# A change to a kernel

A Trainium2 kernel in raw Bass. Each change is traced through the code before it is run; then its result is given, and at the end why.

## The inputs

From the reference program:

~~~python
D_MODEL = 1024
BATCH = 1
SEQ = 256
DEPTH = 2
ROPE_THETA = 10000.0
NORM_EPS = 1e-6
Q_BLOCK = 128
MOBA_HEADS = 8
MOBA_HEAD_DIM = 64
MOBA_BLOCK = 256
MOBA_TOPK = 3
MOBA_Q_CHUNK = 32
DIFF_HEADS = 4
DIFF_HEAD_DIM = 64
DIFF_V_DIM = 2 * DIFF_HEAD_DIM
MOBA_W = MOBA_HEADS * MOBA_HEAD_DIM
DIFF_QK_W = DIFF_HEADS * 2 * DIFF_HEAD_DIM
DIFF_V_W = DIFF_HEADS * DIFF_V_DIM
EVEN_IN = 3 * MOBA_W + 2 * DIFF_QK_W + DIFF_V_W
EVEN_MIX = MOBA_W + DIFF_V_W
EVEN_SPLITS = (MOBA_W, 2 * MOBA_W, 3 * MOBA_W, 3 * MOBA_W + DIFF_QK_W, 3 * MOBA_W + 2 * DIFF_QK_W)
MLA_HEADS = 16
MLA_Q_RANK = 256
MLA_KV_RANK = 128
MLA_NOPE = 64
MLA_ROPE = 32
MLA_V = 64
ODD_IN = MLA_Q_RANK + MLA_KV_RANK + MLA_ROPE
ODD_MIX = MLA_HEADS * MLA_V
N_GROUPS = 4
EXPERTS_PER_GROUP = 8
N_EXPERTS = N_GROUPS * EXPERTS_PER_GROUP
EXPERT_TOPK = 2
EXPERT_FF = 256
N_EVEN = (DEPTH + 1) // 2
N_ODD = DEPTH // 2
kernel_name = "hybrid_moba_diffattn_mla_hiermoe"
_drawn_inputs = setup_inputs
def setup_inputs(seed: int = 0) -> dict:
    key = jax.random.key(seed)
    ks = jax.random.split(key, 32)
    D = D_MODEL
    def nrm(k, shape, scale):
        return jax.random.normal(k, shape, jnp.float32) * scale
    return {
        "x": nrm(ks[0], (BATCH, SEQ, D), 1.0),
        "attn_norm": 1.0 + nrm(ks[1], (DEPTH, D), 0.02),
        "ev_w_in": nrm(ks[2], (N_EVEN, D, EVEN_IN), D ** -0.5),
        "ev_lambda_q1": nrm(ks[3], (N_EVEN, DIFF_HEAD_DIM), 0.1),
        "ev_lambda_k1": nrm(ks[4], (N_EVEN, DIFF_HEAD_DIM), 0.1),
        "ev_lambda_q2": nrm(ks[5], (N_EVEN, DIFF_HEAD_DIM), 0.1),
        "ev_lambda_k2": nrm(ks[6], (N_EVEN, DIFF_HEAD_DIM), 0.1),
        "ev_subln": 1.0 + nrm(ks[7], (N_EVEN, DIFF_V_DIM), 0.02),
        "ev_w_out": nrm(ks[8], (N_EVEN, EVEN_MIX, D), EVEN_MIX ** -0.5),
        "od_w_in": nrm(ks[9], (N_ODD, D, ODD_IN), D ** -0.5),
        "od_q_norm": 1.0 + nrm(ks[10], (N_ODD, MLA_Q_RANK), 0.02),
        "od_kv_norm": 1.0 + nrm(ks[11], (N_ODD, MLA_KV_RANK), 0.02),
        "od_w_q_up": nrm(ks[12], (N_ODD, MLA_Q_RANK, MLA_HEADS * (MLA_NOPE + MLA_ROPE)), MLA_Q_RANK ** -0.5),
        "od_w_kv_up": nrm(ks[13], (N_ODD, MLA_KV_RANK, MLA_HEADS * (MLA_NOPE + MLA_V)), MLA_KV_RANK ** -0.5),
        "od_w_out": nrm(ks[14], (N_ODD, ODD_MIX, D), ODD_MIX ** -0.5),
        "ffn_norm": 1.0 + nrm(ks[15], (DEPTH, D), 0.02),
        "moe_w_group": nrm(ks[16], (DEPTH, D, N_GROUPS), D ** -0.5),
        "moe_b_group": nrm(ks[17], (DEPTH, N_GROUPS), 0.01),
        "moe_w_expert": nrm(ks[18], (DEPTH, D, N_EXPERTS), D ** -0.5),
        "moe_b_expert": nrm(ks[19], (DEPTH, N_EXPERTS), 0.01),
        "moe_w_gate": nrm(ks[20], (DEPTH, N_EXPERTS, D, EXPERT_FF), D ** -0.5),
        "moe_w_up": nrm(ks[21], (DEPTH, N_EXPERTS, D, EXPERT_FF), D ** -0.5),
        "moe_w_down": nrm(ks[22], (DEPTH, N_EXPERTS, EXPERT_FF, D), EXPERT_FF ** -0.5),
        "final_norm": 1.0 + nrm(ks[23], (D,), 0.02),
    }
def setup_inputs(seed=0):
    import zlib
    import numpy as np
    out = dict(_drawn_inputs(seed))
    spreads = {}
    factors = {'ev_lambda_q2': 8.0,
     'od_q_norm': 5.362,
     'od_kv_norm': 2.848,
     'moe_b_group': 3.764,
     'moe_b_expert': 3.341,
     'final_norm': 2.904}
    for name, (base, spread) in spreads.items():
        noise = np.random.default_rng([zlib.crc32(name.encode()), seed]).standard_normal(out[name].shape)
        drawn = base * np.exp(spread * noise) if base else spread * noise
        out[name] = __import__('jax').numpy.asarray(drawn.astype(out[name].dtype))
    for name, factor in factors.items():
        out[name] = (out[name] * factor).astype(out[name].dtype)
    return out
~~~

## The kernel

This version passes the check below. Parts that the changes do not touch are left out, as marked.

~~~python
import math
from contextlib import ExitStack
import concourse.bass as bass
from concourse import mybir
F32 = mybir.dt.float32
I32 = mybir.dt.int32
U32 = mybir.dt.uint32
ALU = mybir.AluOpType
ACT = mybir.ActivationFunctionType
AX = mybir.AxisListType
P = 128
EPS = 1e-6
BIG = 1e30
SLOTS = 32
LANES = 4
SLOTS_W = 5
def trunk(nc, x, attn_norm, ev_w_in, ev_lambda_q1, ev_lambda_k1, ev_lambda_q2, ev_lambda_k2, ev_subln, ev_w_out,
          od_w_in, od_q_norm, od_kv_norm, od_w_q_up, od_w_kv_up, od_w_out, ffn_norm, moe_w_group, moe_b_group,
          moe_w_expert, moe_b_expert, moe_w_gate, moe_w_up, moe_w_down, final_norm, rope_tab, out):
    _, S, D = x.shape
    T = S // P
    C = D // P
    LAYERS = attn_norm.shape[0]
    NG = moe_w_group.shape[2]
    NE = moe_w_expert.shape[2]
    EPG = NE // NG
    FF = moe_w_gate.shape[3]
    FC = FF // P
    QUARTS = NE // LANES
    HD = ev_lambda_q1.shape[1]
    HALF = HD // 2
    DV = ev_subln.shape[1]
    DH = ev_w_in.shape[2] // 512
    QR, KR = od_q_norm.shape[1], od_kv_norm.shape[1]
    ODN = od_w_in.shape[2]
    RR = ODN - QR - KR
    NH1 = 16
    QH = od_w_q_up.shape[2] // NH1
    NOPE = QH - RR
    LAM_INIT = 0.8 - 0.6 * math.exp(-0.3 * 0)
    SCALE = [HD ** -0.5, QH ** -0.5]
    assert T == 2 and C == 8 and FC == 2 and DH == 6 and QH == 96 and NE * 8 == S
    ctx = ExitStack()
    with ctx:
        def sb(name, shape, dt=F32):
            return ctx.enter_context(nc.sbuf_tensor(name, shape, dt))
        def sem(name):
            return ctx.enter_context(nc.semaphore(name))
        ps = [ctx.enter_context(nc.psum_tensor(f"ps{i}", [P, 512], F32)) for i in range(8)]
        UNIT = 2 * 2 * C * FF
        assert UNIT == LANES * FC * D
        weights = sb("weights", [P, SLOTS_W, UNIT])
        w_gu = weights[:, :, :].rearrange("p s (e k c f) -> p s e k c f", e=2, k=2, c=C)
        w_dn = weights[:, :, :].rearrange("p s (e c n) -> p s e c n", e=LANES, c=FC)
        GU_AT = [[0, 1], [3, 4]]
        DN_AT = 2
        stream_raw = [weights[:, 3, UNIT // 2 * h:UNIT // 2 * (h + 1)] for h in range(2)]
        qk_raw = weights[:, 4, :]
        kv_up_raw = weights[:, DN_AT, 0:P * NH1]
        qT0 = qk_raw[:, 0:8 * S].rearrange("p (b s) -> p b s", b=8)
# ... lines 61 to 64 left out
        hT = sb("hT", [P, C, S])
# ... lines 66 to 68 left out
        scr = sb("scr", [P, 3072])
        rot = [scr[:, 512 * i:512 * i + 512] for i in range(2)]
        tmp_cos, tmp_sin = scr[:, 1024:1536], scr[:, 1536:2048]
        prob = [scr[:, 384 * i:384 * i + 384] for i in range(4)]
        probT = [scr[:, 2048:2432], scr[:, 2432:2816], scr[:, 1536:1920]]
        junk = [scr[:, D * t:D * t + D] for t in range(T)]
        junk_late = [scr[:, 2 * D:3 * D], junk[1]]
        on = scr[:, 0:D]
        z1 = scr[:, 2048:2048 + T * ODN].rearrange("p (t n) -> p t n", t=T)
        xgT = scr[:, 0:C * P].rearrange("p (c s) -> p c s", c=C)
        ysb = scr[:, 0:D]
        hid = scr[:, 1024:1280].rearrange("p (c f) -> p c f", c=FC)
        hidT = scr[:, 1280:1536].rearrange("p (c s) -> p c s", c=FC)
        comb = scr[:, 1536:1792]
        pick = scr[:, 1792:2048].rearrange("p (t e s) -> p t e s", t=T, e=LANES)
        sil = scr[:, 1792:2048]
        pickg = scr[:, 2048:2304].rearrange("p (t e s) -> p t e s", t=T, e=LANES)
        kr_in = scr[:, 2880:3072].rearrange("p (t n) -> p t n", t=T)
        lamv = scr[:, 2816:3072].rearrange("p (k n) -> p k n", k=4)
        gain = sb("gain", [P, D])
        lat = gain
        cqT = lat[:, 0:2 * S].rearrange("p (c s) -> p c s", c=2)
# ... lines 91 to 93 left out
        ident = sb("ident", [P, P])
# ... lines 95 to 101 left out
        SMALLS = 4 + 3 + 2 * LAYERS
# ... lines 103 to 106 left out
        idx1 = sb("idx1", [P, NE])
        thr = sb("thr", [1, QUARTS, 8])
        before = sb("before", [1, QUARTS + 1, QUARTS])
# ... lines 110 to 126 left out
        ex2, den, w1, w2 = st[:, 126:128], st[:, 128:130], st[:, 130:132], st[:, 132:134]
        rt = scr[:, 1024:1024 + 6 * T * NE]
        lg, lge, routed, second = (rt[:, T * NE * k:T * NE * (k + 1)].rearrange("p (t e) -> p t e", t=T)
                                   for k in range(4))
        best = rt[:, 4 * T * NE:6 * T * NE].rearrange("p (t k e) -> p t k e", t=T, k=2)
        lgp = sb("lgp", [P, T, 8])[:, :, :]
        top = sb("top", [P, 2, T, 8])[:, :, :, :]
        where = sb("where", [P, 2, T, 8], U32)[:, :, :, :]
        lgg = sb("lgg", [P, T, NG])[:, :, :]
        other = sb("other", [P, T, NG])[:, :, :]
        pos = sb("pos", [P, T, NE])[:, :, :]
        gate = sb("gate", [P, T, NE])[:, :, :]
        exceeds = scr[0:1, 1024:1024 + 8 * QUARTS].rearrange("p (q m) -> p q m", m=8)
        cnt_ge = scr[0:1, 1408:1408 + (QUARTS + 1) * QUARTS].rearrange("p (k q) -> p k q", q=QUARTS)
        def bc(ap, shape, axis):
            for a in axis:
                ap = ap.unsqueeze(a)
            return ap.to_broadcast(shape)
        x_loaded = [sem("x0_loaded"), sem("x1_loaded")]
        smalls_loaded, w_in_first = sem("smalls_loaded"), [sem("w_in_first0"), sem("w_in_first1")]
        gcol_loaded = sem("gcol_loaded")
# ... lines 148 to 166 left out
        L2 = range(LAYERS)
# ... lines 168 to 183 left out
        q_roped, kv_evac, qrT_ready, qT_evac = sem("q_roped"), sem("kv_evac"), sem("qrT_ready"), sem("qT_evac")
        lg_ready = [sem(f"logits_ready{i}") for i in L2]
        gexp = [sem(f"group_exp{i}") for i in L2]
        eexp = [sem(f"expert_exp{i}") for i in L2]
        gmax_ready = [sem(f"group_max{i}") for i in L2]
        emax_ready = [sem(f"expert_max{i}") for i in L2]
        routed_ready = [sem(f"routed{i}") for i in L2]
        pos_ready = [sem(f"pos_ready{i}") for i in L2]
        hp_ready = [sem(f"hp_ready{i}") for i in L2]
        bounds_ready = [sem(f"bounds_ready{i}") for i in L2]
        pick_made = [sem(f"pick_made{i}") for i in L2]
        pick_ready = [sem(f"pick_ready{i}") for i in L2]
        xg_ready = [[sem(f"xg_ready{i}_{h}") for h in range(2)] for i in L2]
        xgT_a = [sem(f"xgT_act{i}") for i in L2]
        xgT_d = [sem(f"xgT_dve{i}") for i in L2]
        cT = [sem(f"comb_transposed{i}") for i in L2]
        comb_sb = [sem(f"comb_sb{i}") for i in L2]
        a_done = [sem(f"gate_up_done{i}") for i in L2]
        silu_done = [sem(f"silu_done{i}") for i in L2]
        hid_ready = [sem(f"hid_ready{i}") for i in L2]
        hidT_ready = [sem(f"hidT_ready{i}") for i in L2]
        hidT_sb = [sem(f"hidT_sb{i}") for i in L2]
        b_half = [sem(f"down_half{i}") for i in L2]
        b_done = [sem(f"down_done{i}") for i in L2]
        y_a = [sem(f"y_act{i}") for i in L2]
# ... lines 209 to 220 left out
        def value_products_at(s):
            return range(4 + 2 * s, 6 + 2 * s) if s < 2 else range(6 + s, 7 + s) if s < 10 else range(0)
# ... lines 223 to 240 left out
        NSTEP = 16
        def unit(layer, s):
            if not 0 <= s < NSTEP:
                return None
            if layer == 1 or s < 8:
                return s
            return 8 + (s - 9) // 2 if s % 2 else None
        def diff(layer, s):
            return layer == 0 and s >= 8
        def buffer_of(layer, u):
            return (u % 2, u - 1) if layer == 0 and u >= 8 else (u % 3, u - 2)
        WO_AT, WO_LOADS = [[0, 1], [1, 0]], [[3, 4], [6, 5]]
        FILL_FROM, FILLS = [12, 7], [7, 12]
        WO_BANK = [[0, 1, 6, 7], [2, 3, 6, 7]]
# ... lines 255 to 259 left out
        def jobs_of(eng, l, q):
            _, pair = nc.values_load_multi_w_load_instructions(
                bounds[0:1, l, bass.ds(q, 2)], engines=[eng.engine], min_val=0, max_val=8 * QUARTS)
            return pair
        def load_router(eng, l):
            eng.dma_start(wr[:, :, 0:NG], moe_w_group[l].rearrange("(p c) g -> p c g", c=C)).then_inc(wr_loaded, 16)
            eng.dma_start(wr[:, :, NG:], moe_w_expert[l].rearrange("(p c) g -> p c g", c=C)).then_inc(wr_loaded, 16)
        block = ctx.enter_context(nc.Block())
        @block.sync
        def _(sp):
            def load_stream(slot, dst, src):
                sp.dma_start(dst, src).then_inc(stream_loaded[slot], 16)
            def load_gu(l, q, part, parity, experts=range(2)):
                for e in experts:
                    for k, w in enumerate((gate_dram, up_dram)):
                        sp.dma_start(w_gu[:, GU_AT[parity][part], e, k].rearrange("p c f -> p (c f)"),
                                     w[l, q * LANES + 2 * part + e]).then_inc((gua_loaded, gub_loaded)[part][parity], 16)
            def load_down(l, q, parity):
                for e in range(LANES):
                    sp.dma_start(w_dn[:, DN_AT, e].rearrange("p c n -> p (c n)"), down_dram[l, q * LANES + e]
                                 ).then_inc(dn_loaded[parity], 16)
            w_in = ev_w_in[0].rearrange("(p c) n -> p c n", c=C)
            w_in_sb = [s.rearrange("p (c n) -> p c n", c=C) for s in stream_raw]
            def load_w_out(l, w, half, h):
                v = w[0].rearrange("(c p) n -> p c n", p=P)
                load_stream(h, stream_raw[h].rearrange("p (c n) -> p c n", c=C // 2), v[:, 4 * half:4 * half + 4, :])
# ... lines 286 to 310 left out
            def jobs_before(l, q):
                return sp.value_load(bounds[0:1, l, bass.ds(q, 1)], min_val=1, max_val=8 * QUARTS)
            def experts(l):
                sp.wait_ge(s_ready, NSTEP * l + NSTEP)
                load_gu(l, 1, 1, 1)
                sp.wait_ge(wo_ready, 4 * l + 4)
                load_gu(l, 1, 0, 1)
                sp.wait_ge(bounds_ready[l], 1)
                with sp.Fori(0, QUARTS // 2 - 1) as i:
                    for half in range(2):
                        q = 2 * i + 2 + half
                        before_last = jobs_before(l, q - 1)
                        sp.wait_ge(a_done[l], before_last)
                        load_gu(l, q, 0, half)
                        sp.wait_ge(b_done[l], before_last)
                        load_down(l, q - 1, 1 - half)
                        load_gu(l, q, 1, half)
                sp.wait_ge(b_done[l], jobs_before(l, QUARTS - 1))
                load_down(l, QUARTS - 1, 1)
            experts(0)
# ... lines 331 to 333 left out
            load_stream(1, stream_raw[1][:, 0:2 * QH * NH1].rearrange("p (c n) -> p c n", c=2),
                        od_w_q_up[0].rearrange("(c p) n -> p c n", p=P))
            sp.wait_ge(b_done[0], jobs_before(0, QUARTS))
            sp.dma_start(kv_up_raw, od_w_kv_up[0]).then_inc(kv_up_loaded, 16)
            load_gu(1, 0, 0, 0)
# ... lines 339 to 355 left out
        def _(pool):
            g = nc.gpsimd
            steps = [0]
            def then(ins):
                steps[0] += 1
                ins.then_inc(pool_step, 1)
                pool.wait_ge(pool_step, steps[0])
# ... lines 363 to 387 left out
            def scale_router(l):
                pool.wait_ge(wr_loaded, 32 * (l + 1))
                pool.wait_ge(early_loaded, 16 * 2)
                g.tensor_tensor(wr[:, :, :], wr[:, :, :], bc(gcol[:, 2 * l + 1, :], [P, C, NG + NE], [2]), ALU.mult
                                ).then_inc(wr_ready, 1)
            scale_router(0)
            pool.wait_ge(kr_evac, 2)
            g.tensor_copy(kT1[NOPE:QH, :, :], bc(krT[NOPE:QH, :], [RR, NH1, S], [1])).then_inc(kr_spread, 1)
            pool.wait_ge(kr_spread, 1)
            scale_router(1)
        @block.tensor
        def _(pe):
            mm, tr = nc.tensor.matmul, nc.tensor.transpose
            def keep_clock(products):
                for i in range(products):
                    mm(ps[6][:, :], ident[:, :], xs[:, 0, 0:512], start=True, stop=True)
            def transpose_x(n, t):
                if n == 0:
                    pe.wait_ge(x_loaded[t], 16)
                else:
                    pe.wait_ge(xr[n][t], 2)
                v = xs[:, t, :].rearrange("s (p c) -> s c p", c=C)
                for h in range(2):
                    for j in range(4):
                        i = tr(ps[2 * t + h][:, P * j:P * j + P], v[:, 4 * h + j, :], ident[:, :])
                    i.then_inc(xT_ready, 1)
# ... lines 414 to 445 left out
            def value_products(which):
                w = stream_raw[1].rearrange("p (c n) -> p c n", c=C)
                for k in which:
                    c, t = divmod(k, T)
                    m = mm(ps[2 + t][:, :], hT[:, c, P * t:P * t + P], w[:, c, :], start=(c == 0), stop=(c == C - 1),
                           skip_group_check=True)
                    if c == C - 1:
                        m.then_inc(z_ready, 1)
# ... lines 454 to 522 left out
            def out_product(l, t, n, c):
                w = stream_raw[WO_AT[l][c // 4]].rearrange("p (c n) -> p c n", c=4)
                return mm(ps[WO_BANK[l][2 * t + n]][:, :], oT[:, c, P * t:P * t + P],
                          w[:, c % 4, 512 * n:512 * n + 512], start=(c == 0), stop=(c == C - 1),
                          skip_group_check=True)
            def out_loaded(l, half):
                pe.wait_ge(stream_loaded[WO_AT[l][half]], 16 * WO_LOADS[l][half])
            def out_products_between(l, s):
                if s - FILL_FROM[l] in range(FILLS[l]):
                    c, n = divmod(s - FILL_FROM[l], 2)
                    if n == 0:
                        if c % 4 == 0:
                            out_loaded(l, c // 4)
                        pe.wait_ge(oT_evac, 6 * l + (4 if l == 0 else c + 1))
                    out_product(l, 0, n, c)
            def rest_of_half0(l):
                for i in range(FILLS[l], 8):
                    out_product(l, 0, i % 2, i // 2)
                pe.wait_ge(pT_evac, 12 * l + (12 if l == 0 else 16))
                for n in range(2):
                    for c in range(4):
                        out_product(l, 1, n, c)
# ... lines 545 to 564 left out
            def residual(t, n):
                mm(ps[2 * t + n][:, :], ident[:, :], xs[:, t, 512 * n:512 * n + 512], start=True, stop=False,
                   skip_group_check=True)
            def router_product(l, t):
                if t == 0:
                    pe.wait_ge(wr_ready, l + 1)
                pe.wait_ge(hT_ready, 6 * l + 4 + t + 1)
                pe.wait_ge(xT_act[l], t + 1)
                for c in range(C):
                    m = mm(ps[4 + t][:, 0:NG + NE], hT[:, c, P * t:P * t + P], wr[:, c, :],
                           start=(c == 0), stop=(c == C - 1))
                m.then_inc(lg_ready[l], 1)
            def transpose_latents(t):
                pe.wait_ge(zn_ready, t + 1)
                for c in range(2):
                    tr(ps[6][:, S * c + P * t:S * c + P * t + P], z1[:, t, P * c:P * c + P], ident[:, :])
                tr(ps[7][:, P * t:P * t + P], z1[:, t, QR:QR + KR], ident[:, :])
                tr(ps[7][0:QH, S + P * t:S + P * t + P], kr_in[:, t, :], ident[:, :]).then_inc(cT_ready, 1)
            def project1():
                pe.wait_ge(stream_loaded[0], 16 * 4)
# ... lines 585 to 632 left out
            def key_value_product(what, i, b):
                wkv = kv_up_raw.rearrange("p (h k d) -> p h k d", h=NH1, k=2)
                if what == "v":
                    t, n = divmod(i, 2)
                    m = mm(b[:, :], ckvT[:, P * t:P * t + P], wkv[:, 8 * n:8 * n + 8, 1, :], start=True, stop=True)
                else:
                    for r in range(2):
                        m = mm(b[0:NOPE, S * r:S * r + S], wkv[:, 2 * i + r, 0, :], ckvT, start=True, stop=True)
                m.then_inc(kvmm_ready, 1)
# ... lines 642 to 655 left out
            def experts(l):
                pe.wait_ge(bounds_ready[l], 1)
                pe.wait_ge(hp_ready[l], 2)
                with pe.Fori(0, QUARTS // 2) as i:
                    for half in range(2):
                        q = 2 * i + half
                        first, end = jobs_of(pe, l, q)
                        gen = 16 * LANES * (QUARTS // 2 * l + 1) + i * (16 * LANES)
                        with pe.Fori(first, end) as job:
                            pe.wait_ge(pick_ready[l], job + 1)
                            for c in range(C):
                                for t in range(T):
                                    m = mm(ps[4 + c // 4][:, P * (c % 4):P * (c % 4) + P], hp[:, t, P * c:P * c + P],
                                           pick[:, t].rearrange("p e s -> p (e s)"), start=(t == 0), stop=(t == 1))
                                if c % 4 == 3:
                                    m.then_inc(xg_ready[l][c // 4], 1)
                            for t in range(T):
                                m = tr(ps[7][:, 256 + P * t:256 + P * t + P], pickg[:, t].rearrange("p e s -> p (e s)"),
                                       ident[:, :])
                            m.then_inc(cT[l], 1)
                            pe.wait_ge(gua_loaded[half], gen)
                            pe.wait_ge(gub_loaded[half], gen)
                            pe.wait_ge(xgT_a[l], job + 1)
                            for c in range(C):
                                if c == 4:
                                    pe.wait_ge(xgT_d[l], job + 1)
                                for e in range(LANES):
                                    m = mm(ps[6][SLOTS * e:SLOTS * e + SLOTS, :], xgT[:, c, SLOTS * e:SLOTS * e + SLOTS],
                                           w_gu[:, GU_AT[half][e // 2], e % 2, :, c, :], start=(c == 0),
                                           stop=(c == C - 1))
                            m.then_inc(a_done[l], 1)
                            pe.wait_ge(hid_ready[l], job + 1)
                            for c in range(FC):
                                m = tr(ps[7][:, P * c:P * c + P], hid[:, c, :], ident[:, :])
                            m.then_inc(hidT_ready[l], 1)
                            pe.wait_ge(dn_loaded[half], gen)
                            pe.wait_ge(hidT_sb[l], job + 1)
                            for n in range(2):
                                for c in range(FC):
                                    for e in range(LANES):
                                        m = mm(ps[4 + n][SLOTS * e:SLOTS * e + SLOTS, :],
                                               hidT[:, c, SLOTS * e:SLOTS * e + SLOTS],
                                               w_dn[:, DN_AT, e, c, 512 * n:512 * n + 512], start=(c == 0),
                                               stop=(c == FC - 1))
                                m.then_inc((b_half, b_done)[n][l], 1)
                            pe.wait_ge(comb_sb[l], job + 1)
                            for n in range(2):
                                pe.wait_ge((y_a, y_d)[n][l], job + 1)
                                for t in range(T):
                                    m = mm(ps[2 * t + n][:, :], comb[:, P * t:P * t + P],
                                           ysb[:, 512 * n:512 * n + 512], start=False, stop=False,
                                           skip_group_check=True)
                                    if n == 1:
                                        m.then_inc((comb0_done, comb_done)[t][l], 1)
# ... lines 710 to 731 left out
        def _(act):
            A = nc.scalar.activation
# ... lines 734 to 747 left out
            def project0():
                for what, i in proj0:
# ... lines 750 to 754 left out
                    elif what == "T":
# ... lines 756 to 759 left out
                        if n % 3 == 0:
                            nc.scalar.copy(qT0[:, b0:b0 + 4, P * t:P * t + P], src).then_inc(qk_evac, 1)
                        else:
                            act.wait_ge(kzero, 1)
# ... lines 764 to 766 left out
            def attention(l):
                for s in range(NSTEP + 4):
# ... lines 769 to 776 left out
                    if u is not None:
                        act.wait_ge(pT_ready, 12 * l + u + 1)
                        buf, used = buffer_of(l, u)
                        if used >= 1:
                            act.wait_ge(pv_done, 12 * l + used)
                        nc.scalar.copy(probT[buf], ps[6 + u % 2][:, 0:3 * P]).then_inc(pT_evac, 1)
                    if l == 1 and s < len(late):
                        key_value_out(*late[s], ps[2 + s % 2])
# ... lines 785 to 799 left out
                    elif u is not None and u % 2:
                        act.wait_ge(pv_done, 12 * l + u + 1)
                        nc.scalar.copy(oT[:, u // 2, :], ps[u // 2 % 2][:, 0:S]).then_inc(oT_evac, 1)
            def project1():
                act.wait_ge(rstd_ready, 2 * 2 + T)
                def latents(t):
                    act.wait_ge(z1_ready, t + 1)
                    A(z1[:, t, :], ps[4 + t][:, 0:ODN], ACT.Identity, scale=rstd[:, t:t + 1]).then_inc(z1_sb, 1)
                    act.wait_ge(z1_sb, t + 1)
                    A(rot[t][:, 0:QR], z1[:, t, 0:QR], ACT.Square, accum_out=ss1[:, t, 0:1])
                    A(rot[t][:, QR:QR + KR], z1[:, t, QR:QR + KR], ACT.Square, accum_out=ss1[:, t, 1:2]
                      ).then_inc(ss1_ready, 1)
                def latent_root(t):
                    act.wait_ge(ms1_ready, t + 1)
                    A(rs1[:, t, :], ms1[:, t, :], ACT.Sqrt).then_inc(rs1_ready, 1)
                def latents_out(t):
                    act.wait_ge(cT_ready, t + 1)
                    for c in range(2):
                        A(cqT[:, c, P * t:P * t + P], ps[6][:, S * c + P * t:S * c + P * t + P], ACT.Identity,
                          scale=gq[:, c:c + 1])
                    A(ckvT[:, P * t:P * t + P], ps[7][:, P * t:P * t + P], ACT.Identity, scale=gkv[:, 0:1]
                      ).then_inc(cT_evac, 1)
                    nc.scalar.copy(krT[NOPE:QH, P * t:P * t + P], ps[7][NOPE:QH, S + P * t:S + P * t + P]
                                   ).then_inc(kr_evac, 1)
# ... lines 824 to 839 left out
            def key_value_out(what, i, b):
                act.wait_ge(kvmm_ready, kv_list.index((what, i)) + 1)
                if what == "v":
                    t, n = divmod(i, 2)
                    nc.scalar.copy(vh[:, t, 512 * n:512 * n + 512], b[:, :]).then_inc(kv_evac, 1)
                else:
                    nc.scalar.copy(kT1[0:NOPE, 2 * i:2 * i + 2, :].rearrange("p h s -> p (h s)"), b[0:NOPE, :]
                                   ).then_inc(kv_evac, 1)
            def route(l):
                act.wait_ge(gmax_ready[l], 1)
                A(lgg[:, :], lgg[:, :], ACT.Exp).then_inc(gexp[l], 1)
                act.wait_ge(emax_ready[l], 1)
                A(ex2, ex2, ACT.Exp).then_inc(eexp[l], 1)
            def experts(l):
                act.wait_ge(bounds_ready[l], 1)
                with act.Fori(0, QUARTS // 2) as i:
                    for half in range(2):
                        q = 2 * i + half
                        first, end = jobs_of(act, l, q)
                        with act.Fori(first, end) as job:
                            act.wait_ge(xg_ready[l][0], job + 1)
                            nc.scalar.copy(xgT[:, 0:4, :].rearrange("p c s -> p (c s)"), ps[4][:, :]
                                           ).then_inc(xgT_a[l], 1)
                            act.wait_ge(a_done[l], job + 1)
                            A(sil, ps[6][:, 0:FF], ACT.Silu).then_inc(silu_done[l], 1)
                            act.wait_ge(hidT_ready[l], job + 1)
                            nc.scalar.copy(hidT[:, :, :].rearrange("p c s -> p (c s)"), ps[7][:, 0:256]
                                           ).then_inc(hidT_sb[l], 1)
                            act.wait_ge(b_half[l], job + 1)
                            nc.scalar.copy(ysb[:, 0:512], ps[4][:, :]).then_inc(y_a[l], 1)
                A(spare, ones[:, 0:1], ACT.Sqrt)
                jobs = act.value_load(bounds[0:1, l, QUARTS:QUARTS + 1], min_val=1, max_val=8 * QUARTS)
                act.wait_ge(comb0_done[l], jobs)
                for n in range(2):
                    nc.scalar.copy(xs[:, 0, 512 * n:512 * n + 512], ps[n][:, :]).then_inc(xr[2 * l + 2][0], 1)
            def small(dst, src, **kw):
                act.dma_start(dst, src, **kw).then_inc(smalls_loaded, 16)
            act.dma_start(gcol[:, 0::2, :], attn_norm.rearrange("l (p c) -> p l c", c=C)).then_inc(gcol_loaded, 16)
            for dst, src in ((gcol[:, 1::2, :], ffn_norm.rearrange("l (p c) -> p l c", c=C)),
                             (rope[:, :, :], rope_tab.rearrange("(t p) f -> p t f", p=P))):
# ... lines 880 to 911 left out
        def _(dve):
            V = nc.vector
            links = [0]
            def link(ins):
                links[0] += 1
                ins.then_inc(chain, 1)
                dve.wait_ge(chain, links[0])
            def norm(n):
                if n == 0:
                    dve.wait_ge(gcol_loaded, 16)
                for t in range(T):
                    norm_tile(n, t)
# ... lines 924 to 938 left out
            def for_router(l, t):
                n = 2 * l + 1
                norm_tile(n, t)
                dve.wait_ge(rstd_ready, 2 * n + t + 1)
                if t == 0:
                    dve.wait_ge(gain_loaded, 16 * (l + 1))
                V.scalar_tensor_tensor(hp[:, t, :].rearrange("s (c p) -> s p c", c=C),
                                       xs[:, t, :].rearrange("s (p c) -> s p c", c=C), rstd[:, t:t + 1],
                                       gain[:, :].rearrange("s (p c) -> s p c", c=C), ALU.mult, ALU.mult
                                       ).then_inc(hp_ready[l], 1)
            def rotate(dst, src, cos, sin, width, h):
                a = tmp_cos[:, 0:width].rearrange("p (n k h) -> p n k h", k=2, h=h)
                b = tmp_sin[:, 0:width].rearrange("p (n k h) -> p n k h", k=2, h=h)
                V.tensor_tensor(a, src, cos, ALU.mult)
                link(V.tensor_tensor(b, src, sin, ALU.mult))
                V.tensor_tensor(dst[:, :, 0, :], a[:, :, 0, :], b[:, :, 1, :], ALU.subtract)
                return V.tensor_tensor(dst[:, :, 1, :], a[:, :, 1, :], b[:, :, 0, :], ALU.add)
            def project0():
# ... lines 957 to 962 left out
                for r, i in enumerate(rope_items):
# ... lines 964 to 977 left out
                    V.tensor_tensor(d[:, :, 0, :], a[:, :, 0, :], b[:, :, 1, :], ALU.subtract)
                    V.tensor_tensor(d[:, :, 1, :], a[:, :, 1, :], b[:, :, 0, :], ALU.add).then_inc(z_roped, 1)
            def attention(l):
                for s in range(NSTEP + 1):
                    if s < NSTEP:
# ... lines 983 to 990 left out
                        if s >= 4:
                            u4 = unit(l, s - 4)
                            dve.wait_ge(pT_ready, 12 * l + (u4 if u4 is not None else unit(l, s - 3)) + 1)
                        V.tensor_tensor_reduce(prob[k][:, 0:P], ps[4 + s % 2][:, 0:P], mask[:, P:2 * P], 1.0, -3.0 * BIG,
                                               ALU.add, ALU.max, mx[:, k, 0:1])
                        link(V.tensor_tensor_reduce(prob[k][:, P:3 * P], ps[4 + s % 2][:, P:3 * P], mask[:, 0:2 * P],
                                                    1.0, -3.0 * BIG, ALU.add, ALU.max, mx[:, k, 1:2]))
                        V.tensor_scalar(nm[:, k, :], mx[:, k, :], -SCALE[l], None, ALU.mult).then_inc(m_ready, 1)
                    if s >= 1:
                        j = s - 1
# ... lines 1001 to 1003 left out
                        if diff(l, j) and j % 2:
# ... lines 1005 to 1008 left out
                            V.scalar_tensor_tensor(prob[k0][:, P:3 * P], prob[k][:, P:3 * P], rs[:, k, 1:2],
                                                   prob[k0][:, P:3 * P], ALU.mult, ALU.add).then_inc(p_ready, 1)
                        else:
                            V.tensor_scalar(prob[k][:, 0:P], prob[k][:, 0:P], rs[:, k, 0:1], None, ALU.mult)
# ... lines 1013 to 1018 left out
            def add_residual(l):
                for t in range(T):
                    for n in range(2):
                        dve.wait_ge(wo_ready, 4 * l + 2 * t + n + 1)
                        v = xs[:, t, 512 * n:512 * n + 512]
                        V.tensor_tensor(v, v, ps[WO_BANK[l][2 * t + n]][:, :], ALU.add).then_inc(xr[2 * l + 1][t], 1)
                        if (t, n) == (1, 0):
                            for_router(l, 0)
                for_router(l, 1)
# ... lines 1028 to 1060 left out
            def route(l):
# ... lines 1062 to 1089 left out
                link(V.tensor_tensor(best, bc(idx[:, :], [P, T, 2, NE], [1, 1]), bc(where[:, 1, :, 0:2], [P, T, 2, NE], [3]),
                                     ALU.is_equal))
                V.tensor_tensor(routed, best[:, :, 0, :], best[:, :, 1, :], ALU.add).then_inc(routed_ready[l], 1)
                E3 = [P, T, NE]
                dve.wait_ge(gexp[l], 1)
# ... lines 1095 to 1104 left out
                link(V.tensor_reduce(cmax, ps[5][0:1, 2 * NE:3 * NE].rearrange("p (q e) -> p q e", e=LANES), AX.X,
                                     ALU.max))
                link(V.tensor_tensor(exceeds, bc(cmax, [1, QUARTS, 8], [2]), thr[:, :, :], ALU.is_gt))
                link(V.tensor_reduce(rnd, exceeds, AX.X, ALU.add))
                link(V.tensor_tensor(cnt_ge[:, :, :], before[:, :, :], bc(rnd, [1, QUARTS + 1, QUARTS], [1]), ALU.mult))
                with nc.allow_low_precision(reason="sums of small whole numbers"):
                    V.tensor_reduce(bounds[:, l, 0:QUARTS + 1], cnt_ge[:, :, :], AX.X, ALU.add
                                    ).then_inc(bounds_ready[l], 1)
                link(V.scalar_tensor_tensor(pos, ps[5][:, 0:2 * NE].rearrange("p (t e) -> p t e", t=T), 1.0, routed,
                                            ALU.add, ALU.mult))
            def experts(l):
                dve.wait_ge(bounds_ready[l], 1)
                with dve.Fori(0, QUARTS // 2) as i:
                    for half in range(2):
                        q = 2 * i + half
                        first, end = jobs_of(dve, l, q)
                        lanes = bass.ds(q * LANES, LANES)
                        with dve.Fori(first, end) as job:
                            for t in range(T):
                                m = V.tensor_tensor(pick[:, t], bc(idx1[:, 0:SLOTS], [P, LANES, SLOTS], [1]),
                                                    bc(pos[:, t, lanes], [P, LANES, SLOTS], [2]), ALU.is_equal)
                            m.then_inc(pick_made[l], 1)
                            dve.wait_ge(pick_made[l], job + 1)
                            for t in range(T):
                                m = V.tensor_tensor(pickg[:, t], pick[:, t], bc(gate[:, t, lanes], [P, LANES, SLOTS], [2]),
                                                    ALU.mult)
                            m.then_inc(pick_ready[l], 1)
                            V.tensor_scalar(pos[:, :, lanes], pos[:, :, lanes], -float(SLOTS), None, ALU.add)
                            dve.wait_ge(xg_ready[l][1], job + 1)
                            V.tensor_copy(xgT[:, 4:8, :].rearrange("p c s -> p (c s)"), ps[5][:, :]).then_inc(xgT_d[l], 1)
                            dve.wait_ge(cT[l], job + 1)
                            V.tensor_copy(comb, ps[7][:, 256:512]).then_inc(comb_sb[l], 1)
                            dve.wait_ge(silu_done[l], job + 1)
                            V.tensor_tensor(hid[:, :, :].rearrange("s c f -> s f c"),
                                            sil.rearrange("s (f c) -> s f c", c=FC),
                                            ps[6][:, FF:2 * FF].rearrange("s (f c) -> s f c", c=FC), ALU.mult
                                            ).then_inc(hid_ready[l], 1)
                            dve.wait_ge(b_done[l], job + 1)
                            V.tensor_copy(ysb[:, 512:1024], ps[5][:, :]).then_inc(y_d[l], 1)
                            dve.wait_ge(y_d[l], job + 1)
                jobs = dve.value_load(bounds[0:1, l, QUARTS:QUARTS + 1], min_val=1, max_val=8 * QUARTS)
                dve.wait_ge(comb_done[l], jobs)
                for n in range(2):
                    V.tensor_copy(xs[:, 1, 512 * n:512 * n + 512], ps[2 + n][:, :]).then_inc(xr[2 * l + 2][1], 1)
            link(V.memset(lgp, -BIG))
            norm(0)
            dve.wait_ge(smalls_loaded, 16 * SMALLS)
            for k in range(2):
                V.tensor_tensor_reduce(lamv[:, 2 * k, :], lamv[:, 2 * k, :], lamv[:, 2 * k + 1, :], 1.0, 0.0, ALU.mult,
                                       ALU.add, lsum[:, k:k + 1])
            V.tensor_scalar(gsub[:, :], gsub[:, :], 1.0 - LAM_INIT, None, ALU.mult).then_inc(lam_sum, 1)
            dve.wait_ge(lam_exp, 1)
            link(V.tensor_tensor(nlam, lexp[:, 1:2], lexp[:, 0:1], ALU.subtract))
# ... lines 1158 to 1166 left out
            for b in range(2):
                V.tensor_tensor(on[:, 512 * b:512 * b + 512].rearrange("p (i d) -> p i d", i=4),
                                ps[2 + b][:, :].rearrange("p (i d) -> p i d", i=4),
                                bc(rso[:, 4 * b:4 * b + 4], [P, 4, DV], [2]), ALU.mult).then_inc(on_ready, 1)
            add_residual(0)
            route(0)
# ... lines 1173 to 1185 left out
_INS = ["x", "attn_norm", "ev_w_in", "ev_lambda_q1", "ev_lambda_k1", "ev_lambda_q2", "ev_lambda_k2", "ev_subln",
# ... lines 1187 to 1189 left out
def kernel(**inputs):
# ... lines 1191 to 1194 left out
    pos = np.arange(seq, dtype=np.float32)[:, None]
# ... lines 1196 to 1203 left out
    for name in _INS:
        a = np.ascontiguousarray(inputs[name])
        arrays[f"in_{name}"] = a
        args.append(nc.dram_tensor(f"in_{name}", a.shape, mybir.dt.from_np(a.dtype), kind="ExternalInput").ap())
    arrays["rope_tab"] = tab
    args.append(nc.dram_tensor("rope_tab", tab.shape, F32, kind="ExternalInput").ap())
    args.append(nc.dram_tensor("out_y", tuple(inputs["x"].shape), F32, kind="ExternalOutput").ap())
# ... lines 1211 to 1214 left out
~~~

## The check

Each version is built for the chip and then run in the instruction-level simulator with its race detector on. The run must end, and the outputs must be finite and agree with the reference within bounds. A version can fail by a data race, a semaphore race, a deadlock, NaN or inf, wrong values, a read of memory that it has not written, or a refusal by the build. The simulator fills memory that was never written with NaN and refuses most reads of bytes that still belong to an earlier tile.

## Change 1, to the kernel above

~~~diff
--- before.py
+++ after.py
@@ -48,6 +48,7 @@
             return ctx.enter_context(nc.semaphore(name))
         ps = [ctx.enter_context(nc.psum_tensor(f"ps{i}", [P, 512], F32)) for i in range(8)]
         UNIT = 2 * 2 * C * FF
+        MAX_ROUNDS = S // SLOTS
         assert UNIT == LANES * FC * D
         weights = sb("weights", [P, SLOTS_W, UNIT])
         w_gu = weights[:, :, :].rearrange("p s (e k c f) -> p s e k c f", e=2, k=2, c=C)
@@ -78,6 +79,7 @@
         xgT = scr[:, 0:C * P].rearrange("p (c s) -> p c s", c=C)
         ysb = scr[:, 0:D]
         hid = scr[:, 1024:1280].rearrange("p (c f) -> p c f", c=FC)
+        hidT_kept = hT[:, :, :].rearrange("p c s -> p (c s)").rearrange("p (r n) -> p r n", r=MAX_ROUNDS)
         hidT = scr[:, 1280:1536].rearrange("p (c s) -> p c s", c=FC)
         comb = scr[:, 1536:1792]
         pick = scr[:, 1792:2048].rearrange("p (t e s) -> p t e s", t=T, e=LANES)
@@ -135,6 +137,7 @@
         lgg = sb("lgg", [P, T, NG])[:, :, :]
         other = sb("other", [P, T, NG])[:, :, :]
         pos = sb("pos", [P, T, NE])[:, :, :]
+        pos_d = scr[:, 2304:2304 + T * NE].rearrange("p (t e) -> p t e", t=T)
         gate = sb("gate", [P, T, NE])[:, :, :]
         exceeds = scr[0:1, 1024:1024 + 8 * QUARTS].rearrange("p (q m) -> p q m", m=8)
         cnt_ge = scr[0:1, 1408:1408 + (QUARTS + 1) * QUARTS].rearrange("p (k q) -> p k q", q=QUARTS)
@@ -190,9 +193,12 @@
         routed_ready = [sem(f"routed{i}") for i in L2]
         pos_ready = [sem(f"pos_ready{i}") for i in L2]
         hp_ready = [sem(f"hp_ready{i}") for i in L2]
+        pos_copied = sem("pos_copied")
         bounds_ready = [sem(f"bounds_ready{i}") for i in L2]
         pick_made = [sem(f"pick_made{i}") for i in L2]
         pick_ready = [sem(f"pick_ready{i}") for i in L2]
+        pickg_ready = [sem(f"pick_times_gate{i}") for i in L2]
+        hid_kept = [sem(f"hidT_kept{i}") for i in L2]
         xg_ready = [[sem(f"xg_ready{i}_{h}") for h in range(2)] for i in L2]
         xgT_a = [sem(f"xgT_act{i}") for i in L2]
         xgT_d = [sem(f"xgT_dve{i}") for i in L2]
@@ -669,10 +675,6 @@
                                            pick[:, t].rearrange("p e s -> p (e s)"), start=(t == 0), stop=(t == 1))
                                 if c % 4 == 3:
                                     m.then_inc(xg_ready[l][c // 4], 1)
-                            for t in range(T):
-                                m = tr(ps[7][:, 256 + P * t:256 + P * t + P], pickg[:, t].rearrange("p e s -> p (e s)"),
-                                       ident[:, :])
-                            m.then_inc(cT[l], 1)
                             pe.wait_ge(gua_loaded[half], gen)
                             pe.wait_ge(gub_loaded[half], gen)
                             pe.wait_ge(xgT_a[l], job + 1)
@@ -688,6 +690,12 @@
                             for c in range(FC):
                                 m = tr(ps[7][:, P * c:P * c + P], hid[:, c, :], ident[:, :])
                             m.then_inc(hidT_ready[l], 1)
+                        with pe.Fori(first, end) as job:
+                            pe.wait_ge(pickg_ready[l], job + 1)
+                            for t in range(T):
+                                m = tr(ps[6][:, P * t:P * t + P], pickg[:, t].rearrange("p e s -> p (e s)"),
+                                       ident[:, :])
+                            m.then_inc(cT[l], 1)
                             pe.wait_ge(dn_loaded[half], gen)
                             pe.wait_ge(hidT_sb[l], job + 1)
                             for n in range(2):
@@ -863,10 +871,16 @@
                             act.wait_ge(a_done[l], job + 1)
                             A(sil, ps[6][:, 0:FF], ACT.Silu).then_inc(silu_done[l], 1)
                             act.wait_ge(hidT_ready[l], job + 1)
-                            nc.scalar.copy(hidT[:, :, :].rearrange("p c s -> p (c s)"), ps[7][:, 0:256]
+                            nc.scalar.copy(hidT_kept[:, bass.ds(act.snap(job % MAX_ROUNDS), 1), :], ps[7][:, 0:256]
+                                           ).then_inc(hid_kept[l], 1)
+                        with act.Fori(first, end) as job:
+                            act.wait_ge(hid_kept[l], job + 1)
+                            nc.scalar.copy(hidT[:, :, :].rearrange("p c s -> p (c s)"),
+                                           hidT_kept[:, bass.ds(act.snap(job % MAX_ROUNDS), 1), :]
                                            ).then_inc(hidT_sb[l], 1)
                             act.wait_ge(b_half[l], job + 1)
                             nc.scalar.copy(ysb[:, 0:512], ps[4][:, :]).then_inc(y_a[l], 1)
+                            act.wait_ge(b_done[l], job + 1)
                 A(spare, ones[:, 0:1], ACT.Sqrt)
                 jobs = act.value_load(bounds[0:1, l, QUARTS:QUARTS + 1], min_val=1, max_val=8 * QUARTS)
                 act.wait_ge(comb0_done[l], jobs)
@@ -1112,6 +1126,12 @@
                                     ).then_inc(bounds_ready[l], 1)
                 link(V.scalar_tensor_tensor(pos, ps[5][:, 0:2 * NE].rearrange("p (t e) -> p t e", t=T), 1.0, routed,
                                             ALU.add, ALU.mult))
+                V.tensor_copy(pos_d, pos).then_inc(pos_copied, 1)
+            def one_hot(ranks, lanes):
+                for t in range(T):
+                    m = V.tensor_tensor(pick[:, t], bc(idx1[:, 0:SLOTS], [P, LANES, SLOTS], [1]),
+                                        bc(ranks[:, t, lanes], [P, LANES, SLOTS], [2]), ALU.is_equal)
+                return m
             def experts(l):
                 dve.wait_ge(bounds_ready[l], 1)
                 with dve.Fori(0, QUARTS // 2) as i:
@@ -1120,25 +1140,27 @@
                         first, end = jobs_of(dve, l, q)
                         lanes = bass.ds(q * LANES, LANES)
                         with dve.Fori(first, end) as job:
-                            for t in range(T):
-                                m = V.tensor_tensor(pick[:, t], bc(idx1[:, 0:SLOTS], [P, LANES, SLOTS], [1]),
-                                                    bc(pos[:, t, lanes], [P, LANES, SLOTS], [2]), ALU.is_equal)
-                            m.then_inc(pick_made[l], 1)
-                            dve.wait_ge(pick_made[l], job + 1)
-                            for t in range(T):
-                                m = V.tensor_tensor(pickg[:, t], pick[:, t], bc(gate[:, t, lanes], [P, LANES, SLOTS], [2]),
-                                                    ALU.mult)
-                            m.then_inc(pick_ready[l], 1)
-                            V.tensor_scalar(pos[:, :, lanes], pos[:, :, lanes], -float(SLOTS), None, ALU.add)
+                            one_hot(pos, lanes).then_inc(pick_ready[l], 1)
                             dve.wait_ge(xg_ready[l][1], job + 1)
                             V.tensor_copy(xgT[:, 4:8, :].rearrange("p c s -> p (c s)"), ps[5][:, :]).then_inc(xgT_d[l], 1)
-                            dve.wait_ge(cT[l], job + 1)
-                            V.tensor_copy(comb, ps[7][:, 256:512]).then_inc(comb_sb[l], 1)
+                            dve.wait_ge(pos_copied, l + 1)
+                            V.tensor_scalar(pos[:, :, lanes], pos[:, :, lanes], -float(SLOTS), None, ALU.add)
                             dve.wait_ge(silu_done[l], job + 1)
                             V.tensor_tensor(hid[:, :, :].rearrange("s c f -> s f c"),
                                             sil.rearrange("s (f c) -> s f c", c=FC),
                                             ps[6][:, FF:2 * FF].rearrange("s (f c) -> s f c", c=FC), ALU.mult
                                             ).then_inc(hid_ready[l], 1)
+                            dve.wait_ge(hid_ready[l], job + 1)
+                        with dve.Fori(first, end) as job:
+                            one_hot(pos_d, lanes).then_inc(pick_made[l], 1)
+                            dve.wait_ge(pick_made[l], job + 1)
+                            for t in range(T):
+                                m = V.tensor_tensor(pickg[:, t], pick[:, t], bc(gate[:, t, lanes], [P, LANES, SLOTS], [2]),
+                                                    ALU.mult)
+                            m.then_inc(pickg_ready[l], 1)
+                            V.tensor_scalar(pos_d[:, :, lanes], pos_d[:, :, lanes], -float(SLOTS), None, ALU.add)
+                            dve.wait_ge(cT[l], job + 1)
+                            V.tensor_copy(comb, ps[6][:, 0:256]).then_inc(comb_sb[l], 1)
                             dve.wait_ge(b_done[l], job + 1)
                             V.tensor_copy(ysb[:, 512:1024], ps[5][:, :]).then_inc(y_d[l], 1)
                             dve.wait_ge(y_d[l], job + 1)
~~~

### Trace

1. The hunks in order.
- `MAX_ROUNDS = S // SLOTS` = 256 / 32 = 8.
- `hidT_kept` views `hT` as 8 blocks of 256 floats.
- `pos_d` is `scr[:, 2304:2368]`.
- New semaphores: `pos_copied`, `pickg_ready[l]`, `hid_kept[l]`, five in all.
- PE: each quart's job loop becomes two (A and B). The `pickg` transposes move to B and from `ps[7][:, 256:512]` to `ps[6][:, 0:256]`.
- ACT: A copies `ps[7]` to `hidT_kept`. B copies that to `hidT`, then `ysb`, and ends on a `b_done` wait.
- DVE route: `V.tensor_copy(pos_d, pos)`. The helper `one_hot` is new.
- DVE experts: A does pick, `xgT`, the `pos` decrement and `hid`. B does pick from `pos_d`, `pickg`, `comb` and `ysb`.

2. Capacity and indexing of `hidT_kept`. `hT` is [P, 8, 256], 2048 floats, and 8 × 256 = 2048. `hidT` holds FC·P = 256 floats, so one block fits. `job` runs across quarts. An expert can receive at most S = 256 tokens, hence at most 8 rounds in a quart. If quart 0 has jobs 0..2 and quart 1 has 3..5, the blocks are 0,1,2 and then 3,4,5. A full quart 6..13 uses 6,7,0,..,5, all distinct. A block is reused only by a later quart, after B has read it.

3. Is `hT` still needed when ACT writes it? `router_product` reads it on PE. The kept copy follows `act.wait_ge(hidT_ready[l], job + 1)`, posted by a PE transpose issued after the router products. The Trainium skill's TensorE page has matmuls complete in program order, so those reads are over. PE had also waited on `hT_ready` and `xT_act` before them, so earlier writers are ordered too. For the next layer, new `hT` contents come from transposes of `xs`, which follow `comb_done` or `comb0_done` ≥ jobs. Those follow y_a, which follows the last ACT read of `hidT_kept`. Closed.

4. PE writes `ps[7][:, 0:256]` for job n+1, and the old `hidT_sb` wait has left loop A. Can ACT still be reading job n? PE must first pass `pe.wait_ge(hid_ready[l], job + 1)`. DVE posts that after `silu_done` n+1, and ACT issues that Silu after its kept copy of job n. ScalarE is strict FIFO, and `xgT_a` n+1 likewise comes after the copy. The transposes cannot start before the copy is finished.

5. `ps[6]` in A: gate/up writes all 512 columns, ACT reads 0:256, and DVE reads 256:512 after `silu_done`, so the two readers do not meet. PE waits `hid_ready` before its transposes, so the bank is drained when B begins. In B the transposes write columns 0:256, DVE waits `cT` and copies `comb`, and PE waits `comb_sb` before the comb products. The next transposes, or the next quart's gate/up with `start=(c == 0)`, follow that. No reader remains. The later matmuls set start in each of the four quadrants, so bits left by the transposes do not matter.

6. `ps[4]`/`ps[5]`. In A, gathers of job n+1 follow the `xgT_a` and `xgT_d` waits of job n. In B, down products of the first job follow those waits too. Down products of job n+1, and the next quart's gathers, follow `pe.wait_ge((y_a, y_d)[n][l], job + 1)`. The copy of `ps[4]` overlaps only writes to `ps[5]`, a different bank.

7. `scr[0:1024]` is both `xgT` and `ysb`. `xgT` n+1 is written after `xg_ready` n+1, issued after the gate/up reads of job n. `ysb` is written after `b_half`/`b_done`, issued after every A read of `xgT`. Next quart's `xgT` follows gathers issued after the last comb products. All ordered through PE.

8. `pick` and `sil` are both `scr[1792:2048]`. In A, DVE writes pick, PE gathers and posts `xg_ready[1]`, and ACT writes `sil` after `a_done`. DVE reads `sil` into `hid`, then waits `hid_ready`. The next `one_hot(pos, lanes)` therefore meets no PE reader, and ACT's write was ordered by `silu_done`. In B `one_hot(pos_d, lanes)` starts in the same state. Its read-back is guarded by `dve.wait_ge(pick_made[l], job + 1)`. B's `pick` has no PE reader. `pickg` is rewritten only after `cT`, so the PE reads are over.

9. `hid`: is it overwritten while PE transposes job n? DVE needs `silu_done` n+1, behind `a_done` n+1, behind PE's transposes of n. `hidT`: the next ACT write comes after `act.wait_ge(b_done[l], job + 1)`. Without it, only `b_half` would stand before the overwrite, with the n=1 products still reading. `b_done` gains one per job, so job 3 waits 4, which matches. `comb` n+1 follows `cT` n+1, issued after the comb products of n.

10. `pos` and `pos_d` on DVE. The computation of `pos` is inside `link`, so the copy reads finished data. The copy posts `pos_copied`: 1 in layer 0, 2 in layer 1, matching `l + 1`. The wait stands in A before the decrement. Can B read `pos_d` first when a quart is empty? A and B share `first, end`, and every quart passes A first. The decrement of `pos` precedes `hid`, whose increment is waited on, before the next `one_hot(pos, ...)`. The decrement of `pos_d` precedes the `y_d` copy, also waited on. For round 2, ranks 33..64 become 1..32 in both tables, so A and B pick the same tokens.

11. Bytes of `pos_d`. `pickg` ends at 2304 and `lamv` starts at 2816. `junk_late[0]` covers 2048:3072 and `probT` covers 2048:2816. Their use before routing precedes `rstd_ready` and `wo_ready`, on which DVE waits in `for_router` and `add_residual`; the square sums themselves are left out. `rt`, `exceeds` and `cnt_ge` lie in 1024:1480. After experts, ACT's further work follows `comb0_done` ≥ jobs. That depends on `comb_sb`, issued on DVE after the last `pos_d` decrement, and VectorE is strict FIFO. `z1` of layer 1 (2048:2880) comes later still.

12. Weight loads. SP refills gate/up part 0 after `a_done` for the whole quart, and `a_done` now completes after A, when the weights are no longer read. Slot 2 is refilled only after `b_done` of the preceding quart, which includes the last down product. PE waits `dn_loaded[half]` at `gen` in every B job. SP depends on nothing from the coming quart, so PE can run A of quart 1 before the down weights arrive. `gen` is 64 in layer 0 at i=0, then 128, unchanged.

13. Deadlock over the split. The A loops exchange `pick_ready`, `xg_ready`, `xgT_a/d`, `a_done`, `silu_done`, `hid_ready`, `hidT_ready`, none needing B. `hid_kept` is posted and awaited on ACT. In B, DVE gives `pickg_ready` first and PE gives `cT`. ACT gives `hidT_sb` before waiting on `b_half`, and PE posts `b_done` before needing `comb_sb` or `y_a`. No cycle. The removed PE wait on `pick_ready` for `pickg` is replaced by `pickg_ready`.

14. Legality. The ACT copies are PSUM to SBUF and SBUF to SBUF, fp32, with partitions from dim 0. The destination is [P, 1, 256] against a [P, 256] source, equal in element count. The Trainium skill does not say how a builder treats the unit dimension or `job % MAX_ROUNDS`. That is an uncertainty, not a finding. `snap` turns the index into a value. SBUF does not grow, since both new views lie in existing tensors.

15. Weighing: no place above yields a failure. The riskiest new access is ACT rewriting `hidT` in loop B, closed by `act.wait_ge(b_done[l], job + 1)`. Next is the reuse of `ps[7]` in loop A, closed by the chain through `silu_done` and `hid_ready`. The remaining doubt is builder acceptance of the dynamic slice. The forecast is a pass.

Verdict before the run: it passes the check (chance of passing: 85 in 100).

### Result

The version passed the check.

## Why change 1 passed

A near version failed with a data race:

~~~text
RaceCondition: Single-core race (core 0)
WRITE(pos) without proper synchronization with prior op READ(pos) which is DVE instruction #233, but this WRITE is only synchronized with DVE instructions through #232.
Prior Instruction I-3068 : DVE TensorTensor out=[dt.float32@scr_set+1792:[[3072, 128], [1, 128]]] in=[dt.float32@idx1_set:[[32, 128], [0, 4], [1, 32]], dt.float32@pos_set:R[DVE_tmp_3071][[64, 128], [1, 4], [0, 32]]] op=AluOpType.is_equal 
[cut]
~~~

From that version to this one:

~~~diff
--- before.py
+++ after.py
@@ -1142,8 +1142,8 @@
                         with dve.Fori(first, end) as job:
                             one_hot(pos, lanes).then_inc(pick_ready[l], 1)
+                            dve.wait_ge(xg_ready[l][1], job + 1)
+                            V.tensor_copy(xgT[:, 4:8, :].rearrange("p c s -> p (c s)"), ps[5][:, :]).then_inc(xgT_d[l], 1)
                             dve.wait_ge(pos_copied, l + 1)
                             V.tensor_scalar(pos[:, :, lanes], pos[:, :, lanes], -float(SLOTS), None, ALU.add)
-                            dve.wait_ge(xg_ready[l][1], job + 1)
-                            V.tensor_copy(xgT[:, 4:8, :].rearrange("p c s -> p (c s)"), ps[5][:, :]).then_inc(xgT_d[l], 1)
                             dve.wait_ge(silu_done[l], job + 1)
                             V.tensor_tensor(hid[:, :, :].rearrange("s c f -> s f c"),
~~~

Loop A is most fragile where DVE lowers the ranks in place. `one_hot(pos, lanes)` reads `pos`, and `V.tensor_scalar(pos[:, :, lanes], pos[:, :, lanes], -float(SLOTS), ...)` overwrites it in the same job.

The line that keeps it right is `dve.wait_ge(xg_ready[l][1], job + 1)`, ahead of the decrement. PE posts `xg_ready[l][1]` only after `pe.wait_ge(pick_ready[l], job + 1)` and its gathers. `pick_ready` comes from the last `one_hot` instruction, so both reads of `pos` are complete.

The near version put the decrement before that wait, with only `dve.wait_ge(pos_copied, l + 1)` between. That wait covers the copy into `pos_d` and says nothing of this job's `one_hot`. The message reports exactly this: WRITE(pos) synchronized through #232, prior READ(pos) #233, I-3068, an `is_equal` TensorTensor into `scr` at 1792, the `t` = 0 half of `pick`.

The old kernel had `dve.wait_ge(pick_made[l], job + 1)` before the decrement, and loop B keeps that wait for `pos_d`.

The deciding rule comes from the message: a VectorE write needs a wait or an explicit drain covering an earlier read, even on the same engine. The Trainium skill's VectorE page measures a missing wait for same-engine read-after-write, not for this write-after-read, so what the near version would do on a chip is not known here.

The trace in hindsight. The forecast was right. The trace did not close the riskiest place: step 10 orders the decrement of `pos` against the next job's `one_hot` and never against this job's read. Step 8 touches the chain ("PE gathers and posts `xg_ready[1]`") without using it for `pos`, and step 15 names `hidT` and `ps[7]` instead.

Step 13 is false in "The removed PE wait on `pick_ready` for `pickg`": that wait stays in loop A, and `pickg_ready` is added in loop B.

Steps 11 and 14 left doubts, one on left-out square sums and one on the builder. The pass settles for the build and simulator that `job % MAX_ROUNDS` with the unit-dimension slice is accepted.

To carry over. When a job loop is split and its waits are moved, pair each in-place update with the same job's earlier read on that engine, and find the wait that proves the read complete, whether direct or through another engine's semaphore.
